# Redistribution of the context tile's PEER dot rows over the head, key, query and attention-step phases, with the matching placement of the replicated-query loads

A Trainium2 kernel in raw Bass, reviewed for correctness before it was run.

## The reference

~~~python
import jax, jax.numpy as jnp
from jax import lax
import numpy as np
D_MODEL = 1024
BATCH = 1
SEQ = 128
DEPTH = 2
DEC_BATCH = 1
DEC_SEQ = 512
PAST_LEN = 128
GRID_W = 64
HGRN_HEADS = 8
HGRN_DK = 128
HGRN_DV = 128
HGRN_WIDTH = HGRN_HEADS * HGRN_DK
HGRN_CHUNK = 64
ATTN_HEADS = 16
KV_HEADS = 4
HEAD_DIM = 64
ATTN_WIDTH = ATTN_HEADS * HEAD_DIM
KV_WIDTH = KV_HEADS * HEAD_DIM
Q_BLOCK = 128
ATTN_SCALE = HEAD_DIM ** -0.5
ROPE_THETA = 10000.0
PEER_HEADS = 8
PEER_KEY_DIM = 256
PEER_HALF = PEER_KEY_DIM // 2
N_KEYS = 128
N_EXPERTS = N_KEYS * N_KEYS
PEER_TOPK = 16
PEER_BLOCK = 128
DEEPNORM_ALPHA = (2 * DEPTH) ** 0.25
DEEPNORM_BETA = (8 * DEPTH) ** -0.25
EPS = 1e-6
IN_SIZES = (HGRN_WIDTH, HGRN_WIDTH, HGRN_WIDTH, HGRN_WIDTH, HGRN_WIDTH, ATTN_WIDTH, KV_WIDTH, KV_WIDTH, D_MODEL, D_MODEL)
IN_COLS = sum(IN_SIZES)
IN_OFFSETS = tuple(np.cumsum(IN_SIZES)[:-1].tolist())
kernel_name = 'hybrid_hgrn2_gqa_peer_diffusion_step'
def layer_norm(x, g, b):
    xf = x.astype(jnp.float32)
    mu = jnp.mean(xf, axis=-1, keepdims=True)
    var = jnp.mean(jnp.square(xf - mu), axis=-1, keepdims=True)
    return ((xf - mu) * lax.rsqrt(var + EPS)).astype(x.dtype) * g + b
def rms_norm(x, g):
    xf = x.astype(jnp.float32)
    return (xf * lax.rsqrt(jnp.mean(xf * xf, axis=-1, keepdims=True) + EPS)).astype(g.dtype) * g
def axial_rope(x, rows):
    L = x.shape[1]
    row = jnp.broadcast_to(jnp.arange(rows, dtype=jnp.float32)[:, None], (rows, GRID_W)).reshape(L)
    col = jnp.broadcast_to(jnp.arange(GRID_W, dtype=jnp.float32)[None, :], (rows, GRID_W)).reshape(L)
    n_freq = HEAD_DIM // 4
    inv = jnp.power(ROPE_THETA, -jnp.arange(n_freq, dtype=jnp.float32) / n_freq)
    ang = jnp.concatenate([row[:, None] * inv, col[:, None] * inv], axis=-1)
    cos = jnp.cos(ang)[None, :, None, :].astype(x.dtype)
    sin = jnp.sin(ang)[None, :, None, :].astype(x.dtype)
    x1, x2 = x[..., :HEAD_DIM // 2], x[..., HEAD_DIM // 2:]
    return jnp.concatenate([x1 * cos - x2 * sin, x1 * sin + x2 * cos], axis=-1)
def gla_chunk_scan(q, k, v, logf, s0):
    B, L, H, _ = q.shape
    n = L // HGRN_CHUNK
    def chunks(t):
        return jnp.moveaxis(t.astype(jnp.float32).reshape(B, n, HGRN_CHUNK, H, t.shape[-1]), 1, 0)
    mask = jnp.tril(jnp.ones((HGRN_CHUNK, HGRN_CHUNK), dtype=bool))[None, :, :, None, None]
    def step(S, inp):
        qc, kc, vc, gc = inp
        b = jnp.cumsum(gc, axis=1)
        decay = jnp.exp(jnp.where(mask, b[:, :, None] - b[:, None, :], -jnp.inf))
        scores = jnp.einsum('bihd,bjhd,bijhd->bhij', qc, kc, decay)
        o = (jnp.einsum('bhij,bjhv->bihv', scores, vc)
             + jnp.einsum('bihd,bhdv->bihv', qc * jnp.exp(b), S))
        b_last = b[:, -1]
        S = (jnp.exp(b_last)[..., None] * S
             + jnp.einsum('bjhd,bjhv->bhdv', kc * jnp.exp(b_last[:, None] - b), vc))
        return S, o
    S, o = lax.scan(step, s0.astype(jnp.float32), (chunks(q), chunks(k), chunks(v), chunks(logf)))
    o = jnp.moveaxis(o, 0, 1).reshape(B, L, H, v.shape[-1])
    return o, S
def hgrn2_branch(hq, hf_fwd, hf_bwd, hi, hg, lb_fwd, lb_bwd, norm_g, s0_fwd, s0_bwd):
    B, L, _ = hq.shape
    def heads(t):
        return t.reshape(B, L, HGRN_HEADS, -1)
    q = heads(jax.nn.silu(hq))
    v = heads(hi)
    def gates(z, lb):
        z = heads(z).astype(jnp.float32)
        lb = lb.reshape(HGRN_HEADS, HGRN_DK)
        f = lb + (1.0 - lb) * jax.nn.sigmoid(z)
        k = (1.0 - lb) * jax.nn.sigmoid(-z)
        return jnp.log(f), k
    logf_f, k_f = gates(hf_fwd, lb_fwd)
    logf_b, k_b = gates(hf_bwd, lb_bwd)
    o_f, s_f = gla_chunk_scan(q, k_f, v, logf_f, s0_fwd)
    def flip(t):
        return jnp.flip(t, axis=1)
    o_b, s_b = gla_chunk_scan(flip(q), flip(k_b), flip(v), flip(logf_b), s0_bwd)
    o = (o_f + flip(o_b)).astype(hq.dtype)
    o = rms_norm(o, norm_g) * heads(jax.nn.silu(hg))
    return o.reshape(B, L, HGRN_WIDTH), s_f, s_b
def attend(q, k, v):
    B, L, H, hd = q.shape
    nb = L // Q_BLOCK
    G = H // KV_HEADS
    qb = jnp.moveaxis(q.reshape(B, nb, Q_BLOCK, KV_HEADS, G, hd), 1, 0)
    def block(qi):
        s = jnp.einsum('bqkgd,bskd->bkgqs', qi, k).astype(jnp.float32) * ATTN_SCALE
        p = jax.nn.softmax(s, axis=-1).astype(v.dtype)
        return jnp.einsum('bkgqs,bskd->bqkgd', p, v)
    o = lax.map(block, qb)
    return jnp.moveaxis(o, 0, 1).reshape(B, L, H * hd)
def peer_mixer(h, w_query, sub_keys, u_tab, v_tab):
    B, L, D = h.shape
    T = B * L
    x = h.reshape(T, D)
    q = (x @ w_query).reshape(T, PEER_HEADS, 2, PEER_HALF)
    s = jnp.einsum('thpd,hpnd->thpn', q, sub_keys).astype(jnp.float32)
    s_top, i_top = lax.top_k(s, PEER_TOPK)
    cand_s = (s_top[:, :, 0, :, None] + s_top[:, :, 1, None, :]).reshape(T, PEER_HEADS, PEER_TOPK * PEER_TOPK)
    cand_i = (i_top[:, :, 0, :, None] * N_KEYS + i_top[:, :, 1, None, :]).reshape(T, PEER_HEADS, PEER_TOPK * PEER_TOPK)
    best_s, best_pos = lax.top_k(cand_s, PEER_TOPK)
    expert = jnp.take_along_axis(cand_i, best_pos, axis=-1)
    gate = jax.nn.softmax(best_s, axis=-1).astype(h.dtype)
    nb = T // PEER_BLOCK
    def block(args):
        xb, eb, gb = args
        a = jax.nn.gelu(jnp.einsum('td,thkd->thk', xb, u_tab[eb]), approximate=False)
        return jnp.einsum('thk,thkd->td', gb * a, v_tab[eb])
    out = lax.map(block, (x.reshape(nb, PEER_BLOCK, D),
                          expert.reshape(nb, PEER_BLOCK, PEER_HEADS, PEER_TOPK),
                          gate.reshape(nb, PEER_BLOCK, PEER_HEADS, PEER_TOPK)))
    return out.reshape(B, L, D)
def trunk_layer(x, mod, w_in, lb_fwd, lb_bwd, hgrn_norm_g, q_norm_g, k_norm_g, w_branch_rec, w_branch_att,
                w_out, ln1_g, ln1_b, ln2_g, ln2_b, peer_w_query, peer_sub_keys, peer_u, peer_v,
                s0_fwd, s0_bwd, ctx_k, ctx_v):
    B, L, _ = x.shape
    sh1, sc1, g1, sh2, sc2, g2 = jnp.split(mod[:, None, :], 6, axis=-1)
    h = x * (1.0 + sc1) + sh1
    hq, hff, hfb, hi, hg, aq, ak, av, ga, gb = jnp.split(h @ w_in, IN_OFFSETS, axis=-1)
    o_rec, s_f, s_b = hgrn2_branch(hq, hff, hfb, hi, hg, lb_fwd, lb_bwd, hgrn_norm_g, s0_fwd, s0_bwd)
    q = rms_norm(aq.reshape(B, L, ATTN_HEADS, HEAD_DIM), q_norm_g)
    k = rms_norm(ak.reshape(B, L, KV_HEADS, HEAD_DIM), k_norm_g)
    v = av.reshape(B, L, KV_HEADS, HEAD_DIM)
    if ctx_k is None:
        o_att = attend(q, k, v)
    else:
        rows = L // GRID_W
        o_att = attend(axial_rope(q, rows),
                       jnp.concatenate([axial_rope(k, rows), ctx_k], axis=1),
                       jnp.concatenate([v, ctx_v], axis=1))
    y = jax.nn.sigmoid(ga) * (o_rec @ w_branch_rec) + jax.nn.sigmoid(gb) * (o_att @ w_branch_att)
    x = layer_norm(DEEPNORM_ALPHA * x + g1 * (y @ w_out), ln1_g, ln1_b)
    h2 = x * (1.0 + sc2) + sh2
    x = layer_norm(DEEPNORM_ALPHA * x + g2 * peer_mixer(h2, peer_w_query, peer_sub_keys, peer_u, peer_v), ln2_g, ln2_b)
    return x, k, v, jnp.stack([s_f, s_b], axis=1).astype(x.dtype)
def setup_inputs(seed: int = 0) -> dict:
    key = jax.random.key(seed)
    ks = jax.random.split(key, 26)
    def nrm(k, shape, s):
        return jax.random.normal(k, shape, jnp.float32) * s
    D = D_MODEL
    return {
        'x_prompt': nrm(ks[0], (BATCH, SEQ, D), 1.0),
        'x_sample': nrm(ks[1], (DEC_BATCH, DEC_SEQ, D), 1.0),
        'cache_attn_k': nrm(ks[2], (DEC_BATCH, DEPTH, PAST_LEN, KV_HEADS, HEAD_DIM), 1.0),
        'cache_attn_v': nrm(ks[3], (DEC_BATCH, DEPTH, PAST_LEN, KV_HEADS, HEAD_DIM), 1.0),
        'state_hgrn': nrm(ks[4], (DEC_BATCH, DEPTH, 2, HGRN_HEADS, HGRN_DK, HGRN_DV), 0.5),
        'c': nrm(ks[5], (DEC_BATCH, D), 1.0),
        'c_ctx': nrm(ks[6], (D,), 1.0),
        'w_mod': nrm(ks[7], (DEPTH, D, 6 * D), 0.5 * D ** -0.5),
        'b_mod': nrm(ks[8], (DEPTH, 6 * D), 0.02),
        'w_in': nrm(ks[9], (DEPTH, D, IN_COLS), D ** -0.5),
        'hgrn_lb_logits': nrm(ks[10], (2, DEPTH, HGRN_WIDTH), 0.1),
        'hgrn_norm_g': 1.0 + nrm(ks[11], (DEPTH, HGRN_DV), 0.02),
        'q_norm_g': 1.0 + nrm(ks[12], (DEPTH, HEAD_DIM), 0.02),
        'k_norm_g': 1.0 + nrm(ks[13], (DEPTH, HEAD_DIM), 0.02),
        'w_branch_rec': nrm(ks[14], (DEPTH, HGRN_WIDTH, D), HGRN_WIDTH ** -0.5),
        'w_branch_att': nrm(ks[15], (DEPTH, ATTN_WIDTH, D), ATTN_WIDTH ** -0.5),
        'w_out': nrm(ks[16], (DEPTH, D, D), DEEPNORM_BETA * D ** -0.5),
        'ln1_g': 1.0 + nrm(ks[17], (DEPTH, D), 0.02),
        'ln1_b': nrm(ks[18], (DEPTH, D), 0.02),
        'ln2_g': 1.0 + nrm(ks[19], (DEPTH, D), 0.02),
        'ln2_b': nrm(ks[20], (DEPTH, D), 0.02),
        'peer_w_query': nrm(ks[21], (DEPTH, D, PEER_HEADS * PEER_KEY_DIM), D ** -0.5),
        'peer_sub_keys': nrm(ks[22], (DEPTH, PEER_HEADS, 2, N_KEYS, PEER_HALF), PEER_HALF ** -0.5),
        'peer_u': nrm(ks[23], (DEPTH, N_EXPERTS, D), D ** -0.5),
        'peer_v': nrm(ks[24], (DEPTH, N_EXPERTS, D), DEEPNORM_BETA),
    }
def reference(x_prompt, x_sample, cache_attn_k, cache_attn_v, state_hgrn, c, c_ctx, w_mod, b_mod, w_in,
              hgrn_lb_logits, hgrn_norm_g, q_norm_g, k_norm_g, w_branch_rec, w_branch_att, w_out,
              ln1_g, ln1_b, ln2_g, ln2_b, peer_w_query, peer_sub_keys, peer_u, peer_v):
    lb = jnp.cumsum(jax.nn.softmax(hgrn_lb_logits.astype(jnp.float32), axis=1), axis=1)
    lb = lb - lb[:, :1]
    zero_state = jnp.zeros((x_prompt.shape[0], HGRN_HEADS, HGRN_DK, HGRN_DV), jnp.float32)
    silu_ctx = jax.nn.silu(c_ctx)[None, :]
    silu_c = jax.nn.silu(c)
    xp, xs = x_prompt, x_sample
    new_k, new_v, new_s = [], [], []
    for l in range(DEPTH):
        shared = (w_in[l], lb[0, l], lb[1, l], hgrn_norm_g[l], q_norm_g[l], k_norm_g[l], w_branch_rec[l],
                  w_branch_att[l], w_out[l], ln1_g[l], ln1_b[l], ln2_g[l], ln2_b[l], peer_w_query[l],
                  peer_sub_keys[l], peer_u[l], peer_v[l])
        xp, k_l, v_l, s_l = trunk_layer(xp, silu_ctx @ w_mod[l] + b_mod[l], *shared,
                                        zero_state, zero_state, None, None)
        new_k.append(k_l)
        new_v.append(v_l)
        new_s.append(s_l)
        xs, _, _, _ = trunk_layer(xs, silu_c @ w_mod[l] + b_mod[l], *shared,
                                  state_hgrn[:, l, 0], state_hgrn[:, l, 1],
                                  cache_attn_k[:, l], cache_attn_v[:, l])
    return (xp, xs, jnp.stack(new_k, axis=1), jnp.stack(new_v, axis=1), jnp.stack(new_s, axis=1))
_drawn_inputs = setup_inputs
def setup_inputs(seed=0):
    import zlib
    import numpy as np
    out = dict(_drawn_inputs(seed))
    spreads = {}
    factors = {'cache_attn_k': 8.0,
     'cache_attn_v': 8.0,
     'state_hgrn': 8.0,
     'hgrn_norm_g': 8.0,
     'q_norm_g': 8.0,
     'k_norm_g': 7.553}
    for name, (base, spread) in spreads.items():
        noise = np.random.default_rng([zlib.crc32(name.encode()), seed]).standard_normal(out[name].shape)
        drawn = base * np.exp(spread * noise) if base else spread * noise
        out[name] = __import__('jax').numpy.asarray(drawn.astype(out[name].dtype))
    for name, factor in factors.items():
        out[name] = (out[name] * factor).astype(out[name].dtype)
    return out
~~~

## The kernel before

This version passed the check below.

Parts that the change does not touch are left out, as marked.

~~~python
from contextlib import ExitStack
import numpy as np
import concourse.bass as bass
from concourse import mybir
F32 = mybir.dt.float32
U32 = mybir.dt.uint32
U8 = mybir.dt.uint8
ALU = mybir.AluOpType
ACT = mybir.ActivationFunctionType
AX = mybir.AxisListType
P = 128
DEPTH = 2
D = 1024
KD = D // P
NT = 5
LT = NT - 1
LAT = LT * P
KEYS = LAT + P
GT = LT - 1
GRP = GT * P
HEADS = 8
KV = 4
HD = 64
QH = 16
GROUP = QH // KV
GRID_W = 64
PEER_H = 8
TOPK = 16
SLOTS = PEER_H * TOPK
NKEYS = 128
N_EXPERTS = NKEYS * NKEYS
CB = 512
ALPHA = float((2 * DEPTH) ** 0.25)
EPS = 1e-6
SCALE = HD ** -0.5
LEVELS = [1, 2, 4, 8, 16, 32, 64]
NL = len(LEVELS)
ROWS = 8
TURNS = SLOTS // ROWS
DIAGS = 4
DIRECT = 96
PAIRS = QH // 2
STEPS = PAIRS * LT
B_MOD, B_GATE, B_HEAD, B_KV, B_Q, B_PART, B_MIX, B_OUT, B_PQ, B_ONE = 0, 4, 6, 14, 15, 17, 25, 33, 35, 39
NB = 47
SH1, SC1, G1, SH2, SC2, G2 = range(6)
CTX_BLOCKS = list(range(B_GATE, B_MIX)) + list(range(B_ONE, NB)) + list(range(B_OUT, B_ONE))
LAT_BLOCKS = list(range(B_GATE, B_PART))
ONE_BLOCKS = list(range(B_ONE, NB)) + list(range(B_OUT, B_ONE))
GRP_BLOCKS = list(range(B_MIX, B_ONE))
GATE_ROWS = 16
HEAD_ROWS = 7
KEY_ROWS = 22
QUERY_ROWS = 4
STEP_ROWS = [3, 3] + [2] * 12
DOT_SLOTS, LATE_SLOTS = 6, 2
SUM_SLOTS = [[8, 9, 10, 11], [12, 13, 14, 15], [2, 3, 4, 5]]
REPS = 4
QG = SLOTS // REPS
BUILD = 4
SEG = QG // 2
def build(nc, ins, outs):
    with ExitStack() as ctx:
        def sb(name, shape, dt=F32):
            return ctx.enter_context(nc.sbuf_tensor(name, shape, dt))
        def sem(name):
            return ctx.enter_context(nc.semaphore(name))
        x = sb("x", [P, NT, D])
        ring = sb("ring", [P, 2, KD, CB])
        idents = sb("ident", [P, P + 32])
        ident, stripes = idents[:, 0:P], idents[:, P:P + 32]
        cos = sb("cos", [P, LT, 32])
        sin = sb("sin", [P, LT, 32])
        iota = sb("iota", [P, TOPK])
        masks = sb("masks", [P, NL + 1, P], U8)
        bmod = sb("bmod", [P, DEPTH, 48])
        modv = sb("modv", [P, 48, 2])
        cond = sb("cond", [P, KD, 2])
        rows_g = sb("rows_g", [P, DEPTH, P + 2 * HD])
        lbz = sb("lbz", [P, 2, DEPTH, HEADS])
        lbf = sb("lbf", [P, DEPTH * 2 * HEADS])
        omlb = sb("omlb", [P, DEPTH * 2 * HEADS])
        small = sb("small", [P, 256])
        layer_base = sb("layer_base", [P, 1])
        eidx = sb("eidx", [P, 2, SLOTS])
        hT = sb("hT", [P, KD, LAT])
        arena = sb("arena", [P, 33696])
        banks = ctx.enter_context(nc.psum_tensor("banks", [P, 8, CB], F32))
        def pair(b, n):
            return banks[:, b:b + 2, :].rearrange("p a n -> p (a n)")[:, 0:n]
        def kv_bank(g):
            return (4, 5, 6, 7, 0, 1, 2, 3)[g % 8]
        def sum_bank(t):
            return 4 + 2 * ((t - 1) % 2)
        class Region:
            def __init__(self, at, end):
                self.at, self.end = at, end
            def take(self, n):
                self.at += n
                assert self.at <= self.end, (self.at, self.end)
                return arena[:, self.at - n:self.at]
        def r3(ap, b):
            return ap.rearrange("p (a b) -> p a b", b=b)
        keysum = {0: 0, 1: 3}
        query = {0: 2, 1: 1}
        def halves_of(units, width, at, n, s, lo, up):
            base = units[:, lo * width + at:lo * width + at + n]
            return bass.AP(tensor=base.tensor, offset=base.offset,
                           ap=[list(base.ap[0]), [2 * s, n // (2 * s)], [(up - lo) * width + s, 2], [1, s]])
        def level_queries(units, width, t, s):
            return halves_of(units, width, t * P, P, s, query[1], query[0])
        def unit(units, width, n):
            return units[:, n * width:(n + 1) * width]
        orecT = r3(arena[:, 0:4096], LAT)
        oattT = r3(arena[:, 4096:8192], LAT)
        grow = [arena[:, 8192 + j * D:8192 + (j + 1) * D] for j in range(ROWS)]
        reg = Region(28416, 33696)
        bs, bp, bq, paf, pbf, e1, e2 = (reg.take(SLOTS) for _ in range(7))
        diag = [reg.take(P) for _ in range(DIAGS)]
        eid = r3(reg.take(2 * SLOTS), SLOTS)
        av, wv = reg.take(SLOTS), reg.take(SLOTS)
        gates = [reg.take(SLOTS), reg.take(SLOTS)]
        h2c = reg.take(D)
        acc = reg.take(D)
        spare = reg.take(D)
        gsum = small[:, 232:240]
        ring0, ring1 = (ring[:, s].rearrange("p k n -> p (k n)") for s in range(2))
        row_buf = grow + [y[:, j * D:(j + 1) * D] for y in (ring0, ring1) for j in range(4)]
        rep = [arena[:, 14336 + b * D:14336 + (b + 1) * D] for b in range(2)]
        blocks = [acc[:, b * CB:(b + 1) * CB] for b in range(2)]
        modrows = arena[:, 0:4 * P]
        chT, crecT, cattT = (r3(arena[:, 18432 + j * D:18432 + (j + 1) * D], P) for j in range(3))
        reg = Region(0, 18432)
        cksum, csc, chq, chv = (reg.take(D) for _ in range(4))
        cunits = reg.take(4 * D)
        ckeep1, ckeepn = reg.take(2 * D), reg.take(2 * D)
        ckmix = reg.take(D)
        ckdT = [reg.take(D) for _ in range(2)]
        cosq, co1, csgate = reg.take(D), reg.take(D), reg.take(D)
        reg = Region(21504, 33696)
        chnew = r3(reg.take(2 * D), D)
        cqkv = reg.take(1536)
# ... lines 143 to 155 left out
        S = [r3(reg.take(4 * P), P) for _ in range(2)]
# ... lines 157 to 163 left out
        KT = r3(reg.take(2 * KEYS), KEYS)
# ... lines 165 to 168 left out
        PT = [r3(reg.take(2 * KEYS), P), r3(arena[:, 28416:28416 + 2 * KEYS], P)]
# ... lines 170 to 272 left out
        INIT_X, INIT = 16 * 4, 16 * 8
        dots_end = GATE_ROWS + HEADS * HEAD_ROWS + KEY_ROWS + QUERY_ROWS
        ring0_last = 24
        late_rows = dots_end // DOT_SLOTS * DOT_SLOTS
# ... lines 277 to 286 left out
        for l in range(DEPTH):
# ... lines 288 to 291 left out
            for t in range(2, NT):
                for r in range(SLOTS):
                    uses[ROWS + r % ROWS] += 1
                    landed[l, 2 + t, r] = 16 * uses[ROWS + r % ROWS]
        assert dots_end + sum(STEP_ROWS) == SLOTS and QG == STEPS
        gelu_step = len(STEP_ROWS) + 1
        def dots_by(n):
            return dots_end + sum(STEP_ROWS[0:n])
        block = ctx.enter_context(nc.Block())
        @block.sync
# ... lines 302 to 408 left out
        def _(act):
# ... lines 410 to 459 left out
            for l in range(DEPTH):
# ... lines 461 to 544 left out
                phase_barrier(act, "act")
                def replicate(seg):
                    if seg > 1:
                        act.wait_ge(rep_free, 1)
                        act.sem_inc(rep_free, -1)
                    j = seg % REPS
                    for part in range(4):
                        act.dma_start(rep[seg % 2][32 * part:32 * part + 32, :], h2c[32 * j:32 * j + 32, :]
                                      ).then_inc(rep_full[seg % 2], 16)
                def one_mix(tl):
                    act.dma_start(tl.sk.rearrange("p a n -> p (a n)"),
                                  ins["sk"][l:l + 1].rearrange("a p n -> p (a n)")).then_inc(sk_full, 16)
                    load_norm(tl.ln1, 0, ln_full)
                    for n in range(4):
                        f, b = n % 2, 2 * n
                        act.wait_ge(sg_free[f], 1)
                        act.sem_inc(sg_free[f], -1)
                        arrived(b)
                        nc.scalar.activation(sgone[f], banks[:, b, :], ACT.Sigmoid).then_inc(bank_free[b], 1)
                        act.drain().then_inc(sg_ready[f], 1)
                    for v in range(3):
                        copy_out(tl.bc[:, v], 4 * (v % 2))
                    act.drain().then_inc(bc_ready, 1)
                    for f in range(2):
                        arrived(2 + f)
                        nc.scalar.copy(tl.yT[:, 4 * f:4 * f + 4, :], r3(banks[:, 2 + f, :], P)).then_inc(bank_free[2 + f], 1)
                    act.drain().then_inc(yt_ready, 1)
                    if tl is one_tile:
                        copy_out(bc2c, 4)
                        act.drain().then_inc(g2_ready, 1)
                    square_root(1)
                    turned(tl.h, 6)
                    if tl is ctx_tile:
                        replicate(0)
                        replicate(1)
                    def query_block(n):
                        arrived(n % 2)
                        nc.scalar.copy(qTone[n % 2], banks[:, n % 2, :]).then_inc(bank_free[n % 2], 1)
                        act.drain().then_inc(qt_ready, 1)
                    def score_block(n):
                        b = 2 + n % 2
                        arrived(b)
                        nc.scalar.copy(tl.stage[:, n * CB:(n + 1) * CB], banks[:, b, :]).then_inc(bank_free[b], 1)
                        act.drain().then_inc(stage_ready, 1)
                    for n in range(4):
                        query_block(n)
                        if n:
                            score_block(n - 1)
                    score_block(3)
                one_mix(ctx_tile)
                def load_states(h):
                    for d in range(2):
                        n = (l * 2 + d) * HEADS + h
                        act.dma_start(S[d][:, 3 * d, :], ins["state"][n:n + 1].rearrange("a p n -> p (a n)")
                                      ).then_inc(s0_full, 16)
                def queries_in(b):
                    arrived(4)
                    nc.scalar.activation(hq[b], banks[:, 4, :], ACT.Silu).then_inc(bank_free[4], 1)
                def keys_in(b, d, h):
                    bank, n = 5 + d, (l * 2 + d) * HEADS + h
                    keys, keep = unit(decayed[b], LAT, keysum[d]), unit(keep1[b], LAT, d)
                    arrived(bank)
                    nc.scalar.activation(keys, banks[:, bank, :], ACT.Sigmoid, scale=-1.0)
                    nc.scalar.activation(keep, banks[:, bank, :], ACT.Sigmoid).then_inc(bank_free[bank], 1)
                    act.drain()
                    nc.scalar.activation(keys, keys, ACT.Copy, scale=omlb[:, n:n + 1])
                    nc.scalar.activation(keep, keep, ACT.Identity, bias=lbf[:, n:n + 1], scale=omlb[:, n:n + 1])
                    act.drain().then_inc(gate_ready, 1)
                def values_in(b):
                    arrived(7)
                    nc.scalar.copy(hv[b], banks[:, 7, :]).then_inc(bank_free[7], 1)
                    act.drain().then_inc(v_ready, 1)
                def output_in(h):
                    arrived(3)
                    nc.scalar.copy(orecT[:, h, :], banks[:, 3, :]).then_inc(bank_free[3], 1)
                def head(h):
                    b, more = h % 2, h < HEADS - 1
                    if h:
                        output_in(h - 1)
                    if more:
                        queries_in(1 - b)
                        keys_in(1 - b, 0, h + 1)
                        keys_in(1 - b, 1, h + 1)
                    for d in range(2):
                        arrived(2 - 2 * d)
                        nc.scalar.copy(kdT[d], banks[:, 2 - 2 * d, :]).then_inc(bank_free[2 - 2 * d], 1)
                        act.drain().then_inc(kdt_ready, 1)
                    arrived(1)
                    nc.scalar.activation(osq, banks[:, 1, :], ACT.Square).then_inc(osq_ready, 1)
                    if more:
                        load_states(h + 1)
                        values_in(1 - b)
                    square_root(LT)
                    if h % 2 == 0:
                        replicate(2 + h // 2)
                for g in range(2 * LT):
                    arrived(g)
                    nc.scalar.activation(sgate[:, g % LT, g // LT * CB:(g // LT + 1) * CB], banks[:, g, :],
                                         ACT.Silu).then_inc(bank_free[g], 1)
                exponentiate(gates[0])
                load_states(0)
                queries_in(0)
                keys_in(0, 0, 0)
                keys_in(0, 1, 0)
                values_in(0)
                for h in range(HEADS):
                    head(h)
                output_in(HEADS - 1)
                phase_barrier(act, "act")
                act.dma_start(kpast, ins["cache_k"][l:l + 1].rearrange("a p n -> p (a n)")).then_inc(past_full, 16)
                act.dma_start(vpast, ins["cache_v"][l:l + 1].rearrange("a p n -> p (a n)")).then_inc(past_full, 16)
                act.wait_ge(ctx_gates, 1)
                act.sem_inc(ctx_gates, -1)
                for j in range(REPS):
                    for part in range(4):
                        nc.scalar.copy(gates[1][32 * part:32 * part + 32, QG * j:QG * (j + 1)],
                                       gates[0][32 * j:32 * j + 32, :].rearrange("p (q a) -> p q a", a=4)[:, :, part])
                act.drain().then_inc(ctx_gated, 1)
                ctx_gelu(0)
                for g in range(3 * LT):
                    b = kv_bank(g)
                    c = (1024, 0, 512)[g // LT]
                    arrived(b)
                    nc.scalar.copy(qkv[:, g % LT, c:c + CB], banks[:, b, :]).then_inc(bank_free[b], 1)
                    if g % LT == LT - 1:
                        act.drain().then_inc(qkv_ready, 1)
                    if g == LT + 1:
                        square_root(LT * KV)
                        replicate(6)
                    if g == 2 * LT + 1:
                        square_root(LT * 8)
                        replicate(7)
                for kp in range(2):
                    arrived(2 * kp)
                    nc.scalar.copy(KT[:, kp, :], pair(2 * kp, KEYS)).then_inc(bank_free[2 * kp], 1)
                    act.drain().then_inc(kt_ready, 1)
                def exponentials(n, half):
                    act.wait_ge(low_ready[half], 1)
                    act.sem_inc(low_ready[half], -1)
                    nc.scalar.activation(pr[n % 2][half], score_bank[half], ACT.Exp,
                                         bias=low[n % 2][:, half:half + 1], scale=-1.0,
                                         accum_out=psum[n % 3][:, half:half + 1]).then_inc(prob_ready[half], 1)
                    if half:
                        act.drain().then_inc(psum_ready, 1)
                def sums_out():
                    arrived(1)
                    nc.scalar.copy(sums_tile, rec_bank)
                    act.drain().then_inc(sums_ready, 1)
                def turned_block(n, first, last):
                    arrived(4)
                    nc.scalar.copy(PT[n % 2][:, first:last, :], at_bank(4, last - first)).then_inc(bank_free[4], 1)
                arrived(4)
                nc.scalar.copy(qTs[0], banks[:, 4, :]).then_inc(bank_free[4], 1)
                act.drain().then_inc(query_ready, 1)
                for half in range(2):
                    exponentials(0, half)
                for n in range(STEPS):
                    more = n + 1 < STEPS
                    if n == gelu_step:
                        ctx_gelu(1)
                    turned_block(n, 0, 4)
                    turned_block(n, 4, 8)
                    if more:
                        exponentials(n + 1, 0)
                        exponentials(n + 1, 1)
                    if n:
                        sums_out()
                    arrived(4)
                    if n + LT < STEPS:
                        m = n + LT
                        nc.scalar.copy(qTs[m // LT % 2][:, m % LT * P:(m % LT + 1) * P], query_bank)
                    nc.scalar.copy(PT[n % 2][:, 8:10, :], at_bank(4, 2)).then_inc(bank_free[4], 1)
                    act.drain().then_inc(turned_ready, 1)
                    if n in (1, 10):
                        square_root(LT * 4)
                sums_out()
                copy_out(acc, 6)
                act.drain().then_inc(ctx_summed, 1)
                phase_barrier(act, "act")
                one_mix(one_tile)
                for n in range(KD):
                    f = n % 2
                    if n == 2:
                        exponentiate(gates[0])
                    act.wait_ge(sg_free[f], 1)
                    act.sem_inc(sg_free[f], -1)
                    for c in range(2):
                        arrived(4 * f + c)
                        nc.scalar.activation(sg[f][:, c * GRP:(c + 1) * GRP], banks[:, 4 * f + c, 0:GRP], ACT.Sigmoid
                                             ).then_inc(bank_free[4 * f + c], 1)
                    act.drain().then_inc(sg_ready[f], 1)
                for t in range(2, NT):
                    square_root(1)
                for t in range(2, NT):
                    if t == NT - 1:
                        gelu(0, SLOTS).then_inc(gelu_ready, 1)
                    turned(hT[:, :, (t - 1) * P:t * P], 2 * (t % 2))
                def query_part(u):
                    b = u % 2
                    arrived(b)
                    nc.scalar.copy(qT_grp[:, u, :], banks[:, b, 0:GRP]).then_inc(bank_free[b], 1)
                    act.drain().then_inc(qt_ready, 1)
                def score_part(unit, u):
                    b, keys = 2 + u % 2, slice(unit * NKEYS, (unit + 1) * NKEYS)
                    arrived(b)
                    nc.scalar.copy(one_tile.stage[:, keys], banks[:, b, 0:NKEYS])
                    nc.scalar.copy(scores[:, :, keys], r3(banks[:, b, NKEYS:GRP], NKEYS)).then_inc(bank_free[b], 1)
                for n in range(4):
                    for u in range(4):
                        query_part(u)
                        if u:
                            if n == 0 and u == 1:
                                act.wait_ge(x_normed, 1)
                                act.sem_inc(x_normed, -1)
                            score_part(4 * n + u - 1, u - 1)
                    score_part(4 * n + 3, 3)
# ... lines 761 to 1403 left out
        def _(dve):
            V = nc.vector
# ... lines 1406 to 1493 left out
            for l in range(DEPTH):
# ... lines 1495 to 1723 left out
                jobs = {"at": 0}
                def ctx_rows(count):
                    for r in range(jobs["at"], jobs["at"] + count):
                        slot, seg, c = row_slot(0, r), r // SEG, dot_column(r)
# ... lines 1728 to 1769 left out
                    dve.drain().then_inc(idx_ready, 1)
                def one_mix(tl):
                    ids_of = ctx_ids if tl is ctx_tile else one_ids
                    for n in range(4):
                        f, b = n % 2, 2 * n + 1
                        dve.wait_ge(sg_ready[f], 1)
                        dve.sem_inc(sg_ready[f], -1)
                        arrived(b)
                        c = slice(n // 2 * CB, (n // 2 + 1) * CB)
                        op = V.tensor_tensor(sgone[f], sgone[f], banks[:, b, :], ALU.mult)
                        op.then_inc(bank_free[b], 1)
                        dve.drain()
                        if f:
                            V.tensor_tensor(tl.y[:, c], sgone[0], sgone[1], ALU.add)
                            dve.drain().then_inc(sg_free[0], 1)
                            dve.drain().then_inc(sg_free[1], 1)
                            dve.drain().then_inc(y_ready, 1)
                    dve.wait_ge(bc_ready, 1)
                    dve.sem_inc(bc_ready, -1)
                    dve.wait_ge(ln_full, 16)
                    dve.sem_inc(ln_full, -16)
                    gain, base, scale, shift = tl.ln1[:, 0], tl.ln1[:, 1], tl.bc[:, 1], tl.bc[:, 2]
                    V.tensor_tensor(tl.rows, base, scale, ALU.mult)
                    dve.drain()
                    V.tensor_tensor(shift, shift, tl.rows, ALU.add)
                    V.tensor_tensor(scale, scale, gain, ALU.mult)
                    if tl is one_tile:
                        dve.wait_ge(g2_ready, 1)
                        dve.sem_inc(g2_ready, -1)
                        dve.wait_ge(ctx_summed, 1)
                        dve.sem_inc(ctx_summed, -1)
                        second_norm(0, acc, bc2c, None, 0)
                    t = tl.t
                    xc, stats, mv = x[:, t, :], small[:, 64:76], small[:, 128:130]
                    for h in range(2):
                        add_branch(t, h, h, tl.bc, tl.tmp)
                        V.bn_stats(stats[:, 6 * h:6 * h + 6], xc[:, h * CB:(h + 1) * CB])
                    dve.drain()
                    V.bn_aggr(mv, r3(stats, 6))
                    dve.drain()
                    V.tensor_scalar(small[:, 0:1], mv[:, 1:2], EPS, None, ALU.add)
                    inverse_root(1)
                    norm_rows(h2c, xc, mv[:, 0:1], small[:, 0:1], scale, shift).then_inc(h2_ready, 1)
                    norm_rows(xc, xc, mv[:, 0:1], small[:, 0:1], gain, base)
                    for n in range(4):
                        if n < 2:
                            dve.wait_ge(stage_ready, 1)
                            dve.sem_inc(stage_ready, -1)
                        first_level(tl, tl.stage, 4 * n, 4 * n + 4)
                        candidates(tl, 2 * n, 2 * n + 2)
                        second_level(tl, 2 * n, 2 * n + 2)
                        positions(gates[0], 2 * n, 2 * n + 2)
                        look_up_both(tl, 2 * n)
                        if n == 1:
                            dve.wait_ge(stage_ready, 2)
                            dve.sem_inc(stage_ready, -2)
                            ids_of(0)
                    ids_of(1)
                    if tl is one_tile:
                        softmax(gates[0])
                one_mix(ctx_tile)
                def decays(b):
                    dve.wait_ge(gate_ready, 2)
                    dve.sem_inc(gate_ready, -2)
                    V.tensor_tensor(ksum, unit(decayed[b], LAT, keysum[0]), unit(decayed[b], LAT, keysum[1]), ALU.add
                                    ).then_inc(ksum_ready, 1)
                    for d in range(2):
                        V.tensor_tensor(unit(decayed[b], LAT, query[d]), hq[b], unit(keep1[b], LAT, d), ALU.mult)
                    mix_keys(kmix, decayed[b], LAT, 0, LAT, 1).then_inc(level_ready, 1)
                def head(h):
                    b, more = h % 2, h < HEADS - 1
                    arrived(0)
                    place(sc, LT, NL, banks[:, 0, :], 0)
                    keep, spot = keep1[b], 0
                    for n, s in enumerate(LEVELS):
                        bank, m = 2 - 2 * (n % 2), LAT // s
                        arrived(bank)
                        first, second = level(decayed[b], LAT, keep, s)
                        if s == P // 2:
                            dve.drain().then_inc(level_ready, 1)
                        else:
                            mix_keys(kmix, decayed[b], LAT, 0, LAT, 2 * s).then_inc(level_ready, 1)
                        place(sc, LT, n, banks[:, bank, :], bank)
                        keep = tot.rearrange("p d t -> p (d t)") if s == P // 2 else keepn[:, spot:spot + m]
                        spot += m
                        V.tensor_tensor(keep, first, second, ALU.mult)
                        dve.drain()
                        if n in (1, 4):
                            ctx_rows(1)
                    dve.drain().then_inc(sc_ready, 1)
                    ctx_rows(HEAD_ROWS - 4)
                    dve.wait_ge(s0_full, 32)
                    dve.sem_inc(s0_full, -32)
                    for d in range(2):
                        arrived(2 - 2 * d)
                        added = r3(banks[:, 2 - 2 * d, :], P)
                        for n in ([0, 1, 2], [3, 2, 1])[d]:
                            to = n + 1 - 2 * d
                            V.scalar_tensor_tensor(S[d][:, to, :], S[d][:, n, :], tot[:, d, n:n + 1],
                                                   added[:, n, :], ALU.mult, ALU.add)
                            dve.drain()
                        dve.drain().then_inc(bank_free[2 - 2 * d], 1)
                    dve.drain().then_inc(state_ready, 1)
                    if more:
                        decays(1 - b)
                    ctx_rows(1)
                    dve.wait_ge(osq_ready, 1)
                    dve.sem_inc(osq_ready, -1)
                    V.tensor_reduce(small[:, 0:LT], r3(osq, P), AX.X, ALU.add)
                    dve.drain()
                    V.tensor_scalar(small[:, 0:LT], small[:, 0:LT], 1.0 / P, EPS, ALU.mult, ALU.add)
                    dve.drain().then_inc(var_ready, 1)
                    ctx_rows(1)
                    dve.wait_ge(std_ready, 1)
                    dve.sem_inc(std_ready, -1)
                    V.reciprocal(small[:, 0:LT], small[:, 0:LT])
                    dve.drain()
                    V.tensor_tensor(r3(o1, P), r3(banks[:, 1, :], P), small[:, 0:LT].unsqueeze(2).to_broadcast([P, LT, P]),
                                    ALU.mult).then_inc(bank_free[1], 1)
                    dve.drain()
                    V.tensor_tensor(r3(o1, P), r3(o1, P), rows_g[:, l:l + 1, 0:P].to_broadcast([P, LT, P]), ALU.mult)
                    dve.drain()
                    V.tensor_tensor(r3(o1, P), r3(o1, P), sgate[:, :, h * P:(h + 1) * P], ALU.mult
                                    ).then_inc(o1_ready, 1)
                ctx_rows(GATE_ROWS)
                softmax(gates[0])
                dve.drain().then_inc(ctx_gates, 1)
                decays(0)
                for h in range(HEADS):
                    head(h)
                phase_barrier(dve, "dve")
                def head_norm(c, heads, gain, part, nt1, nt2):
                    n = heads * HD
                    v = qkv[:, :, c:c + n].rearrange("p t (h d) -> p t h d", d=HD)
                    a, b = (y[:, 0:LT * n].rearrange("p (t h d) -> p t h d", t=LT, d=HD) for y in (nt1, nt2))
                    cs, sn = (y[:].unsqueeze(2).to_broadcast([P, LT, heads, 32]) for y in (cos, sin))
                    if part == 0:
                        if c < 768:
                            dve.wait_ge(qkv_ready, 1)
                            dve.sem_inc(qkv_ready, -1)
                        V.tensor_tensor(a, v, v, ALU.mult)
                        dve.drain()
                    if part == 1:
                        V.tensor_reduce(small[:, 0:LT * heads], r3(nt1[:, 0:LT * n], HD), AX.X, ALU.add)
                        dve.drain()
                        V.tensor_scalar(small[:, 0:LT * heads], small[:, 0:LT * heads], 1.0 / HD, EPS, ALU.mult, ALU.add)
                        dve.drain().then_inc(var_ready, 1)
                    if part == 2:
                        dve.wait_ge(std_ready, 1)
                        dve.sem_inc(std_ready, -1)
                        V.reciprocal(small[:, 0:LT * heads], small[:, 0:LT * heads])
                        dve.drain()
                        V.tensor_tensor(v, v, r3(small[:, 0:LT * heads], heads).unsqueeze(3)
                                        .to_broadcast([P, LT, heads, HD]), ALU.mult)
                        dve.drain()
                    if part == 3:
                        V.tensor_tensor(v, v, rows_g[:, l:l + 1, gain:gain + HD].unsqueeze(2)
                                        .to_broadcast([P, LT, heads, HD]), ALU.mult)
                        dve.drain()
                    if part == 4:
                        V.tensor_tensor(a[:, :, :, 0:32], v[:, :, :, 0:32], cs, ALU.mult)
                        V.tensor_tensor(a[:, :, :, 32:64], v[:, :, :, 0:32], sn, ALU.mult)
                    if part == 5:
                        V.tensor_tensor(b[:, :, :, 0:32], v[:, :, :, 32:64], sn, ALU.mult)
                        V.tensor_tensor(b[:, :, :, 32:64], v[:, :, :, 32:64], cs, ALU.mult)
                        dve.drain()
                    if part == 6:
                        V.tensor_tensor(v[:, :, :, 0:32], a[:, :, :, 0:32], b[:, :, :, 0:32], ALU.subtract)
                        V.tensor_tensor(v[:, :, :, 32:64], a[:, :, :, 32:64], b[:, :, :, 32:64], ALU.add)
                        dve.drain()
                wide = arena[:, 4096:6144], arena[:, 6144:8192]
                narrow = arena[:, 6144:7168], arena[:, 7168:8192]
                ctx_rows(KEY_ROWS)
                dve.wait_ge(qkv_ready, 1)
                dve.sem_inc(qkv_ready, -1)
                for part in range(7):
                    head_norm(1024, KV, P + HD, part, *wide)
                dve.drain().then_inc(kn_pe, 1)
                ctx_rows(QUERY_ROWS)
                for part in range(7):
                    head_norm(0, 8, P, part, *wide)
                dve.drain().then_inc(qn_ready, 1)
                def lowest(n):
                    for half in range(2):
                        arrived(2 * half)
                        V.tensor_reduce(low[n % 2][:, half:half + 1], score_bank[half],
                                        AX.X, ALU.min).then_inc(low_ready[half], 1)
                def invert(n):
                    dve.wait_ge(psum_ready, 1)
                    dve.sem_inc(psum_ready, -1)
                    V.reciprocal(psum[n % 3], psum[n % 3]).then_inc(inverse_ready, 1)
                def finish(n):
                    p, qt = divmod(n, LT)
                    dve.wait_ge(sums_ready, 1)
                    dve.sem_inc(sums_ready, -1)
                    V.tensor_tensor(oattT[:, p, qt * P:(qt + 1) * P], out_bank, sums_tile, ALU.mult
                                    ).then_inc(out_free, 1)
                def spread_ahead(n):
                    for k in range(QG // BUILD):
                        if n == (0 if k == 0 else max(1, BUILD * (k - 1)) if k < 4 else max(gelu_step + 1, BUILD * (k - 1))):
                            spread_weights(k)
                lowest(0)
                for n in range(STEPS):
# ... lines 1973 to 1985 left out
                    if 0 <= part < 7:
                        head_norm(512 + 256 * batch, 4, P, part, *narrow)
                        if part == 6:
                            dve.drain().then_inc(qn_ready, 1)
                    if n < len(STEP_ROWS):
                        ctx_rows(STEP_ROWS[n])
                finish(STEPS - 1)
                phase_barrier(dve, "dve")
# ... lines 1994 to 2113 left out
def layout(inputs):
# ... lines 2115 to 2139 left out
    return {
# ... lines 2141 to 2144 left out
        "ident": np.concatenate([np.eye(P), np.tile(np.eye(32), (4, 1))], 1).astype(np.float32), "cos": cos, "sin": sin,
        "iota": np.tile(np.arange(TOPK, dtype=np.float32), (P, 1)),
# ... lines 2147 to 2155 left out
def kernel(**inputs):
# ... lines 2157 to 2160 left out
    for name, a in layout(inputs).items():
        a = np.ascontiguousarray(a)
        arrays[f"in_{name}"] = a
        ins[name] = nc.dram_tensor(f"in_{name}", a.shape, mybir.dt.from_np(a.dtype), kind="ExternalInput").ap()
    shapes = [(1, P, D), (1, LAT, D), (DEPTH, P, KV * HD), (DEPTH, P, KV * HD), (DEPTH * 2 * HEADS, P, P)]
    outs = [nc.dram_tensor(f"out_{i}", s, F32, kind="ExternalOutput").ap() for i, s in enumerate(shapes)]
# ... lines 2167 to 2172 left out
~~~

## The change

The change moves most of the context tile's 128 dot rows into the recurrent-head phase: 11 rows per head instead of 7. The key phase keeps 12 rows and the attention steps keep only 8, so the second gelu can begin at step 5 instead of step 15. Because segments of 16 rows are now used up sooner, the replicated copies of `h2c` are issued from a table, `SEG_AFTER`, after heads 0, 1, 3, 4 and 6. The last copy stays in the QKV evacuation loop.

~~~diff
--- before.py
+++ after.py
@@ -48,12 +48,13 @@
 LAT_BLOCKS = list(range(B_GATE, B_PART))
 ONE_BLOCKS = list(range(B_ONE, NB)) + list(range(B_OUT, B_ONE))
 GRP_BLOCKS = list(range(B_MIX, B_ONE))
 GATE_ROWS = 16
-HEAD_ROWS = 7
-KEY_ROWS = 22
+HEAD_ROWS = 11
+KEY_ROWS = 12
 QUERY_ROWS = 4
-STEP_ROWS = [3, 3] + [2] * 12
+STEP_ROWS = [2] * 4
+SEG_AFTER = {0: 2, 1: 3, 3: 4, 4: 5, 6: 6}
 DOT_SLOTS, LATE_SLOTS = 6, 2
 SUM_SLOTS = [[8, 9, 10, 11], [12, 13, 14, 15], [2, 3, 4, 5]]
 REPS = 4
 QG = SLOTS // REPS
@@ -634,10 +635,10 @@
                     if more:
                         load_states(h + 1)
                         values_in(1 - b)
                     square_root(LT)
-                    if h % 2 == 0:
-                        replicate(2 + h // 2)
+                    if h in SEG_AFTER:
+                        replicate(SEG_AFTER[h])
                 for g in range(2 * LT):
                     arrived(g)
                     nc.scalar.activation(sgate[:, g % LT, g // LT * CB:(g // LT + 1) * CB], banks[:, g, :],
                                          ACT.Silu).then_inc(bank_free[g], 1)
@@ -669,9 +670,8 @@
                     if g % LT == LT - 1:
                         act.drain().then_inc(qkv_ready, 1)
                     if g == LT + 1:
                         square_root(LT * KV)
-                        replicate(6)
                     if g == 2 * LT + 1:
                         square_root(LT * 8)
                         replicate(7)
                 for kp in range(2):
@@ -1853,12 +1853,12 @@
                         keep = tot.rearrange("p d t -> p (d t)") if s == P // 2 else keepn[:, spot:spot + m]
                         spot += m
                         V.tensor_tensor(keep, first, second, ALU.mult)
                         dve.drain()
-                        if n in (1, 4):
+                        if n in (1, 3, 5):
                             ctx_rows(1)
                     dve.drain().then_inc(sc_ready, 1)
-                    ctx_rows(HEAD_ROWS - 4)
+                    ctx_rows(HEAD_ROWS - 7)
                     dve.wait_ge(s0_full, 32)
                     dve.sem_inc(s0_full, -32)
                     for d in range(2):
                         arrived(2 - 2 * d)
@@ -1871,16 +1871,16 @@
                         dve.drain().then_inc(bank_free[2 - 2 * d], 1)
                     dve.drain().then_inc(state_ready, 1)
                     if more:
                         decays(1 - b)
-                    ctx_rows(1)
+                    ctx_rows(2)
                     dve.wait_ge(osq_ready, 1)
                     dve.sem_inc(osq_ready, -1)
                     V.tensor_reduce(small[:, 0:LT], r3(osq, P), AX.X, ALU.add)
                     dve.drain()
                     V.tensor_scalar(small[:, 0:LT], small[:, 0:LT], 1.0 / P, EPS, ALU.mult, ALU.add)
                     dve.drain().then_inc(var_ready, 1)
-                    ctx_rows(1)
+                    ctx_rows(2)
                     dve.wait_ge(std_ready, 1)
                     dve.sem_inc(std_ready, -1)
                     V.reciprocal(small[:, 0:LT], small[:, 0:LT])
                     dve.drain()
~~~

## The check

The check is the build for the chip, then a run in the instruction-level simulator with its race detector on. The run must end, and the outputs must be finite and agree with the reference within bounds. The ways it can end:

A. it passes
B. a data race: two accesses to the same memory (SBUF, PSUM or DRAM) that nothing orders, a PSUM bank conflict among them
C. a semaphore race: a wait that different increments can meet, or an increment or clear that is not ordered with a wait and can change what the wait sees
D. deadlock or hang: instructions wait on each other for ever, whether the build finds the cycle, the simulator stops, or the run times out
E. NaN or inf turns up in an output or on the way
F. wrong values: finite, but they differ from the reference by more than the check allows
G. a read of memory that was never written or still holds another tile's data, or an access out of bounds
H. the build refuses the kernel: no space, an operand or instruction that the hardware rules do not allow, or a check of the builder such as low-precision accumulation
I. the chip stops the program with an error

## The review, before the run

**Row totals.** `dots_end` is 16 + 8·11 + 12 + 4 = 120, and `STEP_ROWS` adds 8, so `assert dots_end + sum(STEP_ROWS) == SLOTS` holds. `QG == STEPS` is 32 == 32. Inside `head` the rows are 3 (at n = 1, 3, 5), then `HEAD_ROWS - 7` = 4, then 2, then 2, which is 11. `late_rows` becomes 120, a multiple of `DOT_SLOTS`.

**Which rows run where.**
- Gate: 0–15.
- Head h: 16+11h to 26+11h, so head 7 ends at row 103.
- Key: 104–115.
- Query: 116–119.
- Steps: 120–127.

With `seg = r // SEG` and SEG = 16, segment s begins at row 16s and reads `rep[s % 2]`. ACT fills that buffer in `replicate(s)`. For s > 1 it first waits on `rep_free`, which must come from the end of segment s−2.

**Segments 2 to 6, checked one by one.**
- Segment 2 is issued after head 0. Segment 0 ended in the gate rows, and the first use is row 32 in head 1. Safe.
- Segment 3 is issued after head 1. Segment 1 ends at row 31, in head 1's block of four. The first use is row 48, the last row of head 2. Safe.
- Segment 4 is issued after head 3. Row 47 is in head 2, and the first use is row 64 in head 4. Safe.
- Segment 5 is issued after head 4. Row 63 is in head 4, and the first use is row 80 in head 5. Safe.
- Segment 6 is issued after head 6. Row 79 is in head 5, and the first use is row 96 in head 7. Safe.

**Segment 7, the place that deserves the least trust.** Its first row is 112, the ninth row of `ctx_rows(KEY_ROWS)`. DVE runs that call right after the phase barrier, before any `head_norm`. Its buffer comes from `replicate(7)`, which ACT still issues at `g == 2 * LT + 1`, that is g = 9. It stands behind `square_root(LT * KV)` at g = 5 and `square_root(LT * 8)` at g = 9.

Each `square_root` answers a `var_ready`, and DVE raises it in part 1 of `head_norm`. The key norm's part 1 comes after all of `ctx_rows(KEY_ROWS)`. The query norm's part 1 comes after `ctx_rows(QUERY_ROWS)` as well.

The cycle is therefore closed. DVE waits at row 112 for `rep_full[1]`. ACT waits at g = 5 for `var_ready`, which DVE would raise only after row 115. ACT never reaches g = 9, so the four DMAs that raise `rep_full[1]` are never issued. Both engines run their streams in order, so neither can step past its wait. Head 7's `var_ready` was already consumed, so no spare count lets ACT through.

The bodies of `ctx_rows` and `square_root` are partly hidden. Even if the use of `rep` lagged by up to seven rows, it would still fall at or before row 119, ahead of the query norm that releases `replicate(7)`.

The old schedule escaped this. Key rows were 72–93, in segments 4 and 5. Row 96 of segment 6 fell in the query rows, after the key norm had released `replicate(6)`. Row 112 fell in the attention steps.

**Semaphore counts.** Segments 2 to 7 are each replicated once and each takes one `rep_free`. The segment-1 increment may arrive before ACT's wait for segment 2. It comes from the same engine and only raises the count, as `stage_ready` already does in the passing version.

**Later phases.** `gelu_step` = 5 comes after the last dot rows at n = 3. `spread_ahead` now places k = 4 at step 12, after the gelu. These look consistent but would not be reached.

**Memory and numerics.** `rep` overlays `grow[6]` and `grow[7]`, which the six dot slots appear to leave free. No arithmetic changes. No new shape, bank or dtype appears.

Chances: A 2%, B 2%, C 1%, D 92%, E 0.5%, F 1%, G 0.5%, H 0.5%, I 0.5%.

Forecast: D.

## The result

The version deadlocked.

~~~text
DeadlockException: Deadlock detected!
simulate(): machine quiescent with 5 timeline(s) still parked — deadlock:
  core 0 I-10397: parked on SemWait { wait: SyncWait { sync_type: semaphore, id: 196, ant_name: Some("var_ready"), wait_mode: sem_ge_imm, wait_value: Some(1), wait_reg: None }, receive_overhead_ns: 4 }
  core 0 I-1187: parked on SemWait { wait: SyncWait { sync_type: semaphore, id: 236, ant_name: Some("row_free4"), wait_mode: sem_ge_imm, wait_value: Some(1), wait_reg: None }, receive_overhead_ns: 8 }
  core 0 I-209: parked on SemWait { wait: SyncWait { sync_type: semaphore, id: 170, ant_name: Some("ring_given"), wait_mode: sem_ge_imm, wait_value: Some(1), wait_reg: None }, receive_overhead_ns: 0 }
  core 0 I-23826: parked on SemWait { wait: SyncWait { sync_type: semaphore, id: 158, ant_name: Some("kn_pe"), wait_mode: sem_ge_imm, wait_value: Some(1), wait_reg: None }, receive_overhead_ns: 12 }
  core 0 I-38306: parked on SemWait { wait: SyncWait { sync_type: semaphore, id: 166, ant_name: Some("rep_full1"), wait_mode: sem_ge_imm, wait_value: Some(64), wait_reg: None }, receive_overhead_ns: 11 }
  Core 0: DVE waits for ACT, ACT waits for DVE.
  Core 0: DVE is stuck at I-38306 (EventSemaphore, just before kernel.py:1732): rep_full1 (Sem166) is 0 and must be >= 64. ACT I-10417 (DMACopy, kernel.py:553) would add 16, but comes 15 instructions after I-10397, where ACT is stuck; 19 more instructions would add to it.
  Core 0: ACT is stuck at I-10397 (EventSemaphore, just before kernel.py:429): var_ready (Sem196) is 0 and must be >= 1. DVE I-38322 (Drain, just before kernel.py:1920) would add 1, but comes 11 instructions after I-38306, where DVE is stuck; 36 more instructions would add to it.
  Core 0: PE is stuck at I-23826 (EventSemaphore, just before kernel.py:1223): kn_pe (Sem158) is 0 and must be >= 1. DVE I-38339 (Drain, just before kernel.py:1732) would add 1, but comes 27 instructions after I-38306, where DVE is stuck; 2 more instructions would add to it.
  Core 0: SP is stuck at I-209 (EventSemaphore, just before kernel.py:307): ring_given (Sem170) is 0 and must be >= 1. PE I-25254 (Drain, just after kernel.py:1276) would add 1, but comes 1157 instructions after I-23826, where PE is stuck; 3 more instructions would add to it.
  Core 0: PL is stuck at I-1187 (EventSemaphore, just before kernel.py:358): row_free4 (Sem236) is 0 and must be >= 1. PE I-24020 (Matmult, kernel.py:1276) would add 1, but comes 151 instructions after I-23826, where PE is stuck; 107 more instructions would add to it.
~~~

## The repair

A later version passed the same check. Against the failing version:

~~~diff
--- before.py
+++ after.py
@@ -656,30 +656,30 @@
                 act.dma_start(vpast, ins["cache_v"][l:l + 1].rearrange("a p n -> p (a n)")).then_inc(past_full, 16)
                 act.wait_ge(ctx_gates, 1)
                 act.sem_inc(ctx_gates, -1)
                 for j in range(REPS):
                     for part in range(4):
                         nc.scalar.copy(gates[1][32 * part:32 * part + 32, QG * j:QG * (j + 1)],
                                        gates[0][32 * j:32 * j + 32, :].rearrange("p (q a) -> p q a", a=4)[:, :, part])
                 act.drain().then_inc(ctx_gated, 1)
                 ctx_gelu(0)
+                replicate(7)
                 for g in range(3 * LT):
                     b = kv_bank(g)
                     c = (1024, 0, 512)[g // LT]
                     arrived(b)
                     nc.scalar.copy(qkv[:, g % LT, c:c + CB], banks[:, b, :]).then_inc(bank_free[b], 1)
                     if g % LT == LT - 1:
                         act.drain().then_inc(qkv_ready, 1)
                     if g == LT + 1:
                         square_root(LT * KV)
                     if g == 2 * LT + 1:
                         square_root(LT * 8)
-                        replicate(7)
                 for kp in range(2):
                     arrived(2 * kp)
                     nc.scalar.copy(KT[:, kp, :], pair(2 * kp, KEYS)).then_inc(bank_free[2 * kp], 1)
                     act.drain().then_inc(kt_ready, 1)
                 def exponentials(n, half):
                     act.wait_ge(low_ready[half], 1)
                     act.sem_inc(low_ready[half], -1)
                     nc.scalar.activation(pr[n % 2][half], score_bank[half], ACT.Exp,
                                          bias=low[n % 2][:, half:half + 1], scale=-1.0,
~~~

## Which parts matter

Each of these was run through the same check:

- only the part of the repair at lines 665 to 665 (from `for g in range(3 * LT):`) of the failing version: deadlocked, as before
- only the part of the repair at lines 676 to 676 (from `replicate(7)`) of the failing version: deadlocked, as before

## Why

**The fault.** The change moves the context tile's dot rows earlier, but `replicate(7)` stays where it was on ACT. The gate rows (16) and the heads (8 · 11 = 88) end at row 103. `ctx_rows(KEY_ROWS)` with `KEY_ROWS = 12` then covers rows 104–115. With the segment taken as `r // SEG` and SEG = 16, row 112, the ninth key row, opens segment 7. That segment reads `rep[1]`, filled by the four DMAs of `replicate(7)`, which together add 64 to `rep_full[1]`.

**Code order on DVE.** After the phase barrier comes `ctx_rows(KEY_ROWS)`. The key `head_norm` comes after it, and its part 1 raises `var_ready`. So the wait for segment 7 stands ahead of that increment.

**Code order on ACT.** The QKV loop reaches `square_root(LT * KV)` at g = 5, which waits for `var_ready`. `replicate(7)` follows at g = 9, behind a second `square_root`. So the DMAs stand behind that wait.

Each engine therefore waits for something the other issues later.

**The tool's message.** DVE is stuck with `rep_full1 (Sem166) is 0 and must be >= 64`. The next increment is an ACT DMACopy 15 instructions past ACT's own stop. The phrase "19 more instructions would add to it" fixes the place. It is the other three DMAs of this `replicate(7)` plus sixteen from segments 1, 3, 5 and 7 of the second layer. So the stop is at segment 7 of the first layer.

ACT is stuck on `var_ready`. The DVE drain that would raise it, I-38322, precedes the `kn_pe` increment, I-38339, so it belongs to the key norm. With the eight head increments already consumed, ACT is at g = 5.

The other three engines are downstream. PE waits for `kn_pe`, which DVE raises after the key norm. SP waits for PE, and the GpSimd engine waits for DVE, which has not yet used row 112 in slot 4.

**Why the old schedule passed.** Its key rows were 72–93, in segments 4 and 5. Row 96 fell in the query rows, after the key norm that let ACT reach `replicate(6)`. Row 112 fell in the attention steps, after both norms.

**The repair.** `replicate(7)` is moved ahead of `for g in range(3 * LT):`, so ACT issues the DMAs before it meets either `square_root`. Its `rep_free` wait can be met there. Segment 5 ends at row 95, the third row of head 7 (rows 93–103), and that lies before the phase barrier ACT has already passed. The buffer handshake is unchanged, so this cures the cycle rather than hiding it.

The runs of the parts show that the move needs both halves:
- **Only the removal at g = 9:** no `replicate(7)` is left, so nothing fills `rep[1]` for row 112. It deadlocked.
- **Only the insertion:** `replicate(7)` is issued twice, making seven `rep_free` waits per layer. If segments 0 to 5 alone raise `rep_free`, they supply just the six credits that the six intended copies use. A shortage at the second copy would explain the deadlock.

**Not settled.** The message of neither partial run is printed. The lines that raise `rep_free` are left out, so where the insertion-only run stopped is an inference. Most of the body of `ctx_rows` and all of `square_root` are also left out; their waits are read from the tool's report.

## On a chip

It would hang on a chip as well, since two in-order instruction streams each wait for an increment the other issues later; no chip run is shown. This rests on the order of the code and on the Trainium skill's page on debugging hangs, which lists unsatisfiable semaphore waits as a cause of hangs.

## The review in hindsight

The review was right, in letter and in cause. The deciding step was to number the rows phase by phase and compare each segment's first row with the ACT position of its copy. That gave "Its first row is 112, the ninth row of `ctx_rows(KEY_ROWS)`", set against "DVE would raise only after row 115". The report names the same two semaphores, `rep_full1` and `var_ready`.

Testing the hidden lines with a lag of seven rows was also sound: 112 + 7 = 119 still precedes the query norm.

Clearing segments 2 to 6 one at a time isolated the only copy that the new schedule had overtaken. The repair's new place for `replicate(7)` bears this out.

## What to carry to other kernels

When a change moves consumers earlier in one engine's stream, recompute the first use of every buffered segment and find where the producing engine issues that segment's fill. List the waits that stand before the fill, and check that none needs an increment the consumer issues only after its own wait. A correct total, such as the row-count assertion here, says nothing about this order. When a fill is moved, remove the old call too: here insertion alone and removal alone both deadlocked.
